# A change to a kernel

A Trainium2 kernel in raw Bass. Each change is traced through the code before it is run; then its result is given, and at the end why.

## The inputs

From the reference program:

~~~python
D_MODEL = 1024
BATCH = 1
SEQ = 256
DEPTH = 2
BLOCK = 128
HEAD_DIM = 64
N_HEADS_FOX = 16
N_HEADS_DIL = 16
WIDTH_FOX = N_HEADS_FOX * HEAD_DIM
WIDTH_DIL = N_HEADS_DIL * HEAD_DIM
DIL_PATTERNS = ((128, 1), (512, 4), (2048, 16))
N_HEADS_RET = 4
RET_QK_DIM = 256
RET_V_DIM = 512
RET_CHUNK = 128
ROT_BASE = 10000.0
EPS = 1e-6
NEG = -1e30
N_EVEN = (DEPTH + 1) // 2
N_ODD = DEPTH // 2
EVEN_IN = 4 * WIDTH_FOX + N_HEADS_FOX + 4 * WIDTH_DIL
EVEN_MIX = WIDTH_FOX + WIDTH_DIL
ODD_IN = 2 * N_HEADS_RET * RET_QK_DIM + 2 * N_HEADS_RET * RET_V_DIM
ODD_MIX = N_HEADS_RET * RET_V_DIM
f32 = jnp.float32
DEPTH_2 = 1
MIX_WIDTH = D_MODEL
SSM_WIDTH = MIX_WIDTH // 2
SSM_GROUP = 16
SSM_GROUPS = SSM_WIDTH // SSM_GROUP
SSM_STATE = 64
ATTN_WIDTH = MIX_WIDTH - SSM_WIDTH
N_Q_HEADS = ATTN_WIDTH // HEAD_DIM
N_KV_HEADS = 2
Q_PER_KV = N_Q_HEADS // N_KV_HEADS
KV_WIDTH = N_KV_HEADS * HEAD_DIM
IN_WIDTH = SSM_WIDTH + ATTN_WIDTH + 2 * KV_WIDTH
WINDOW = 128
NORM_EPS = 1e-6
def setup_inputs(seed=0):
    out = dict(first_inputs(seed))
    for name, value in second_inputs(seed + 1).items():
        if name != "x":
            out[name + "_2"] = value
    return out
def setup_inputs(seed=0):
    import zlib
    import numpy as np
    out = dict(_drawn_inputs(seed))
    spreads = {}
    factors = {'even_norm': 4.076,
     'ssm_lambda_re_2': 200.0,
     'b_glu_2': 5.949,
     'attn_sinks_2': 4.355,
     'odd_norm': 8.0,
     'ssm_lambda_im_2': 34.712,
     'ssm_log_dt_2': 36.872,
     'ssm_b_re_2': 47.72,
     'ssm_b_im_2': 48.4,
     'ssm_c_re_2': 48.368,
     'ssm_c_im_2': 48.184}
    for name, (base, spread) in spreads.items():
        noise = np.random.default_rng([zlib.crc32(name.encode()), seed]).standard_normal(out[name].shape)
        drawn = base * np.exp(spread * noise) if base else spread * noise
        out[name] = __import__('jax').numpy.asarray(drawn.astype(out[name].dtype))
    for name, factor in factors.items():
        out[name] = (out[name] * factor).astype(out[name].dtype)
    return out
~~~

## The kernel

This version passes the check below. Parts that the changes do not touch are left out, as marked.

~~~python
from contextlib import ExitStack
import numpy as np
import concourse.bass as bass
from concourse import mybir
F32 = mybir.dt.float32
F32R = mybir.dt.float32r
I32 = mybir.dt.int32
ACT = mybir.ActivationFunctionType
ALU = mybir.AluOpType
P = 128
S = 256
NB = S // P
D = 1024
KD = D // P
HD = 64
FOX_H = DIL_H = 16
EVEN_W = 1024
RET_H, RET_QK, RET_V = 4, 256, 512
SSM_W, SSM_G, SSM_N, SSM_C = 512, 32, 64, 16
ST = SSM_G * SSM_N // P
CT = SSM_W // P
SINK_H, KV_H = 8, 2
DFF = 2816
KF = DFF // P
ROPE_HALF = 8
EPS = 1e-6
# ... lines 27 to 38 stand in the diff
PI = float(np.float32(np.pi))
TWO_PI_1 = 6.28125
TWO_PI_2 = float(np.float32(np.float32((2 * np.pi - TWO_PI_1) * 2**21).round() / 2**21))
TWO_PI_3 = float(np.float32(2 * np.pi - TWO_PI_1 - TWO_PI_2))
# ... lines 43 to 45 left out
def constant_tables():
# ... lines 47 to 54 left out
    half = RET_QK // 2
# ... lines 56 to 99 left out
def build(nc, t):
# ... lines 101 to 103 left out
    with ExitStack() as ctx:
        sem = lambda name: ctx.enter_context(nc.semaphore(name))
        sb = lambda name, shape, dt=F32: ctx.enter_context(nc.sbuf_tensor(name, shape, dt))
        stage = sb("stage", [P, RING, UNIT])
        w_hi = sb("w_hi", [P, RING, UNIT], F32R)
# ... lines 109 to 116 stand in the diff
        b_turn = big[:, 0:4096].rearrange("p (s c t n) -> p s c t n", s=STEP, c=2, t=CT)
        b_pow = {k: big[:, at:at + 1024].rearrange("p (c n) -> p c n", c=2) for k, at in ((1, 6144), (2, 7168), (3, 4096))}
        c_pow = {k: big[:, at:at + 1024].rearrange("p (c n) -> p c n", c=2) for k, at in ((1, 5120), (2, 6144), (3, 7168), (4, 4096))}
        c_pow_moved = big[:, 5120:8192].rearrange("p (k c n) -> p k c n", k=3, c=2)
        mixed = sb("mixed", [P, NB, D])
# ... lines 122 to 132 left out
        ident = sb("ident", [P, P])
# ... lines 134 to 167 left out
        def over(name, at, shape, dt=F32):
            return nc.alloc_sbuf_tensor_at(name, shape, dt, offset=work_from + 4 * at)
        junk = over("junk", 10240, [P, NB, D])
        q0, k0, v0 = over("q0", 0, [P, 8, S]), over("k0", 2048, [P, 8, S]), over("v0", 4096, [P, NB, 1024])
        gate0 = [over("gate_a", 6144, [P, NB, 1024]), over("gate_b", 8192, [P, NB, 1024])]
# ... lines 173 to 177 left out
        y_lo = over("y_lo", 0, [P, 16, S], F32R)
# ... lines 179 to 182 left out
        qkv = over("qkv", 1024, [P, NB, SINK_H + 3 * KV_H, HD])
        K_AT, V_AT = SINK_H, SINK_H + 2 * KV_H
# ... lines 185 to 195 left out
        ps = ctx.enter_context(nc.psum_tensor("ps", [P, 8 * BANK], F32))
        def bank(b, width=BANK, at=0):
            return ps[:, b * BANK + at:b * BANK + at + width]
        landed = [sem(f"unit_landed_{i}") for i in range(RING)]
        hi_ready, lo_ready, lo_ready_pool, unit_used = sem("hi_ready"), sem("lo_ready"), sem("lo_ready_pool"), sem("unit_used")
        drained = [sem("chunk_drained_even"), sem("chunk_drained_odd")]
        x_in, x_rest_in, ident_in, rows_in, late_in, masks_in, wf_in, b_in_landed, c_in_landed, tables_in, params_in = sem("x_in"), sem("x_rest_in"), sem("ident_in"), sem("rows_in"), sem("late_in"), sem("masks_in"), sem("wf_in"), sem("b_in_landed"), sem("c_in_landed"), sem("tables_in"), sem("params_in")
        row_a_in, row_b_in, out_stored = sem("row_a_in"), sem("row_b_in"), sem("out_stored")
        fills = sem("fills")
        squared, rstd_ready, rstd_in_ready = sem("squared"), sem("rstd_ready"), sem("rstd_in_ready")
        diag_ready, row_done, row_taken, mixed_ready = sem("diag_ready"), sem("row_done"), sem("row_taken"), sem("mixed_ready")
        down_scaled, down_copied, block_done, block_squared, mix_block, block_mean = sem("down_scaled"), sem("down_copied"), sem("block_done"), sem("block_squared"), sem("mix_block"), sem("block_mean")
        turned, act_hi, act_lo = sem("turned"), sem("act_hi"), sem("act_lo")
        x_ready, h_ready, mix_gained = sem("x_ready"), sem("h_ready"), sem("mix_gained")
        dve_step, act_step, pool_step = sem("dve_step"), sem("act_step"), sem("pool_step")
        col_turned, col_ready = sem("col_turned"), sem("col_ready")
        ldt_ready, dt_ready, mdt_ready, mag_ready = sem("ldt_ready"), sem("dt_ready"), sem("mdt_ready"), sem("mag_ready")
        ang_ready, trig_ready = sem("ang_ready"), sem("trig_ready")
        b_wide_ready, b_turned, b_ready = sem("b_wide_ready"), sem("b_turned"), sem("b_ready")
        c_wide_ready, c_turned, c_ready = sem("c_wide_ready"), sem("c_turned"), sem("c_ready")
        wf_hi_ready, wf_lo_ready, f_done, f_abs, f_exp, f_ln = (sem(n) for n in ("wf_hi_ready", "wf_lo_ready", "f_done", "f_abs", "f_exp", "f_ln"))
        cum_ready, v_block_ready = sem("cum_ready"), sem("v_block_ready")
# ... lines 218 to 224 stand in the diff
        b_pow_ready, c_pow_ready, lag_done, lag_copied, lag_ready, fade_ready = (sem(n) for n in ("b_pow_ready", "c_pow_ready", "lag_done", "lag_copied", "lag_ready", "fade_ready"))
        gelu_hi_ready, gelu_ready, gelu_lo_ready = sem("gelu_hi_ready"), sem("gelu_ready"), sem("gelu_lo_ready")
        rope_ready, qk_turned, qk_ready = sem("rope_ready"), sem("qk_turned"), sem("qk_ready")
        ret_stats = sem("ret_stats")
        sink_sum, sink_exped, y_attn_ready = sem("sink_sum"), sem("sink_exped"), sem("y_attn_ready")
        sig_ready, ssm_out_ready = sem("sig_ready"), sem("ssm_out_ready")
        ff_raw_ready, silu_ready, ff_ready, ff_hi_ready, ff_lo_ready, ff_part = sem("ff_raw_ready"), sem("silu_ready"), sem("ff_ready"), sem("ff_hi_ready"), sem("ff_lo_ready"), sem("ff_part")
        def ffn_result(c, g):
            at = (4 * (c % 2) + 2 * g) * BANK
            return ps[:, at:at + 2 * BANK].rearrange("p (m v n) -> p m v n", m=2, v=2)
        def result(name, width=BANK):
            if name[0] == "down":
                at = (4 + 2 * name[1]) * BANK
                return ps[:, at:at + 2 * BANK].rearrange("p (b n) -> p b n", b=2)
            n = number[name]
            return ps[:, (n % 2) * 2 * BANK:(n % 2) * 2 * BANK + 2 * BANK].rearrange("p (b n) -> p b n", b=2)[:, :, 0:width]
        def chunk_done(eng, name):
            eng.wait_ge(unit_used, last_unit[name] + 1)
        def chunk_drained(eng, name):
            n = number[name]
# ... lines 245 to 251 stand in the diff
        lower_by_pool = [last_unit[v] + 1 + i for v in (("va", 1), ("vb", 1)) for i in range(3)]
        def wait_lower(eng, u):
            if u in lower_by_pool:
# ... lines 255 to 260 stand in the diff
            done = sum(copied_by_act(i) == copied_by_act(n) for i in range(n + 1))
            eng.wait_ge(prob_copied_act if copied_by_act(n) else prob_copied, done)
        def squared_count(i):
            return sum(2 * NB if n in SPLIT else NB for n in range(i + 1))
        w_even = t["even_w_in"].rearrange("(t p) n -> p t n", p=P)
        even_at = {"qa": 0, "ka": 1024, "va": 2048, "ga": 3072, "fa": 4096, "qb": 4112, "kb": 5136, "vb": 6160, "gb": 7184}
# ... lines 267 to 276 left out
        def unit_source(name, j):
# ... lines 278 to 286 left out
            if kind == "ffn":
                at = (j % 2) * DFF + c * 256
                return w_gu[:, (j // 2) * 4:(j // 2 + 1) * 4, at:at + 256]
            if kind in ("mix_attn", "mix_ssm"):
                at = CT if kind == "mix_attn" else 0
# ... lines 292 to 299 left out
        def _(sp_eng):
            def load_x(c, arrived):
                half = slice(c * 512, (c + 1) * 512)
                for b in range(NB):
                    sp_eng.dma_start(x[:, b, half], t["x"][b * P:(b + 1) * P, half]).then_inc(arrived, 16)
            load_x(0, x_in)
            for name, (first, units, per, _) in chunks.items():
                for j in range(units):
# ... lines 308 to 312 left out
                    if u == TABLES_AT:
                        for dst, src in ((rot[:], t["rot"]), (steps[:], t["steps"]), (decay, t["decay"])):
                            sp_eng.dma_start(dst, src).then_inc(late_in, 16)
                    if u >= RING:
                        wait_lower(sp_eng, u - RING)
                    dst = stage[:, u % RING, :].rearrange("p (t n) -> p t n", t=per)
                    sp_eng.dma_start(dst, unit_source(name, j)).then_inc(landed[u % RING], 16)
            for b in range(NB):
                for c in range(2):
                    half = slice(c * 512, (c + 1) * 512)
                    sp_eng.wait_ge(h_ready, NB + 2 * b + c + 1)
                    sp_eng.dma_start(t["out"][b * P:(b + 1) * P, half], x[:, b, half]).then_inc(out_stored, 16)
            sp_eng.wait_ge(out_stored, 16 * 2 * NB)
        @block.gpsimd
        def _(pool):
# ... lines 328 to 340 left out
            for dst, src in ((inv_freq[:], t["inv_freq"]), (parity[:], t["parity"])):
                pool.dma_start(dst, src).then_inc(tables_in, 16)
# ... lines 343 to 360 left out
            for i in range(2):
                for a in range(2):
                    dst = c_wide[i].rearrange("p (t a n) -> p t a n", t=CT, a=2)[:, :, a, :]
                    nc.gpsimd.tensor_scalar(dst, c_in[i][:], parity[:, a:a + 1], None, ALU.mult).then_inc(c_wide_ready, 1)
            def times_a(dst, src, tmp, conj):
                ar, ai = (sp[n][:].unsqueeze(2).to_broadcast([P, ST, 32]) for n in ("ar", "ai"))
                part = lambda v: v.rearrange("p (t n) -> p t n", t=ST)
# ... lines 368 to 375 left out
            def split_lo(i):
                u = lower_by_pool[i]
                pool.wait_ge(hi_ready, u + 1)
                nc.gpsimd.tensor_tensor(w_lo[:, u % RING, :], stage[:, u % RING, :], w_hi[:, u % RING, :].bitcast(F32), ALU.subtract).then_inc(lo_ready_pool, 1)
            def scale_gates(g):
                pool.wait_ge(inv_ready, g + 1)
                dst = gate0[g // 2][:, :, (g % 2) * 512:(g % 2) * 512 + 512].rearrange("p b (h d) -> p b h d", d=HD)
# ... lines 383 to 505 left out
        def _(act):
            next_unit = [0]
            def split_hi(until):
                for u in range(next_unit[0], min(until, n_units)):
# ... lines 510 to 512 left out
                    nc.scalar.activation(w_hi[:, u % RING, :], stage[:, u % RING, :], ACT.Copy).then_inc(hi_ready, 1)
# ... lines 514 to 521 left out
            def squares(i, src, junk, sums=sumsq):
                for b in range(NB):
                    nc.scalar.activation(junk(b), src(b), ACT.Square, accum_out=sums[:, 2 * i + b:2 * i + b + 1]).then_inc(squared, 1)
            def squares_half(i, c, src):
                half = slice(c * 512, (c + 1) * 512)
                squares(i, lambda b: src[:, b, half], lambda b: junk[:, b, half], (sumsq, sumsq_b)[c])
            def hi_of_turned(first, tiles, at, gain):
                for k in range(tiles):
                    act.wait_ge(turned, first + (k | 1) + 1)
                    nc.scalar.activation(act_t[:, at + k, :], ps[:, 4 * BANK + ((at + k) % 8) * S:4 * BANK + ((at + k) % 8 + 1) * S], ACT.Copy,
                                         scale=col[:, gain + k:gain + k + 1]).then_inc(act_hi, 1)
            def out_and_turn(kind, i, first, gain):
# ... lines 534 to 542 left out
                hi_of_turned(first + 4, 4, 4, gain + 4)
            def hi_of_ret(h):
                for b in range(2):
                    act.wait_ge(turned, 2 * KD + 8 + 2 * h + b + 1)
# ... lines 547 to 554 stand in the diff
            nc.scalar.activation(rstd_in_q[:], neg_half[:, 0:NB], ACT.Copy)
            act.wait_ge(col_ready, 1)
            hi_of_turned(0, 4, 0, COL_EVEN)
            split_hi(2)
# ... lines 559 to 572 left out
            for half, kind in enumerate(("ga", "gb")):
                for c in range(2):
# ... lines 575 to 580 left out
                    if (kind, c) == ("gb", 0):
                        act.wait_ge(wf_in, 16)
                        act.wait_ge(fills, 1)
                        nc.scalar.activation(wf_hi[:], wf[:], ACT.Copy).then_inc(wf_hi_ready, 1)
            act.wait_ge(f_abs, 1)
            nc.scalar.activation(gate_f[:, 2], gate_f[:, 1], ACT.Exp).then_inc(f_exp, 1)
            act.wait_ge(f_exp, 1)
# ... lines 588 to 605 stand in the diff
                        if part:
                            act.wait_ge(c_pow_ready, 1)
                        for i in range(4):
                            nc.scalar.activation(b_turn[:, 2 * part + i // 2, i % 2], bank(4 + i).rearrange("p (t n) -> p t n", t=CT), ACT.Copy).then_inc(b_ready, 1)
                for c in range(2):
# ... lines 611 to 617 left out
                    for b in range(NB - c):
                        ins = nc.scalar.activation(v0[:, b, c * 512:(c + 1) * 512], result((v, c))[:, b, :], ACT.Copy, scale=rstd[:, b:b + 1])
                    ins.then_inc(drain_sem((v, c)), 1)
                for n in range(16 * half + 2, 16 * half + 16):
                    if copied_by_act(n - 2):
                        copy_prob_act(n - 2)
# ... lines 624 to 632 stand in the diff
                    ahead((kind, c))
            act.wait_ge(lag_done, 1)
            for q in range(4):
                r = slice(32 * q, 32 * q + 32)
                nc.scalar.activation(lag[r, :, :, r].rearrange("p s t n -> p t s n"), ps[r, 7 * BANK:8 * BANK].rearrange("p (t s n) -> p t s n", t=CT, s=STEP),
                                     ACT.Copy).then_inc(lag_copied, 1)
# ... lines 639 to 673 left out
            for b in range(NB):
                heads = result(("skv", 0), 256)[:, b, :].rearrange("p (h d) -> p h d", d=HD)
# ... lines 676 to 682 left out
            nc.scalar.activation(k_t[:], bank(1).rearrange("p (k n) -> p k n", k=2), ACT.Copy).then_inc(qk_ready, 1)
            act.wait_ge(qk_turned, 3)
            nc.scalar.activation(q_t[:, 2:4, :].rearrange("p m n -> p (m n)"), bank(3), ACT.Copy).then_inc(qk_ready, 1)
# ... lines 686 to 719 left out
            for c in range(2):
                for b in range(NB):
                    act.wait_ge(mixed_ready, 2 * c + b + 1)
                    half = slice(c * 512, (c + 1) * 512)
                    nc.scalar.activation(junk[:, b, half], mixed[:, b, half], ACT.Square, scale=D**-0.5, accum_out=(sumsq, sumsq_b)[c][:, 12 + b:13 + b]).then_inc(squared, 1)
# ... lines 725 to 728 left out
            def ff_hi_of(c):
                act.wait_ge(ff_ready, c + 1)
                nc.scalar.activation(ff_hi[:, 2 * c:2 * c + 2, :], ff_val[:, c % 2, :].rearrange("p (k n) -> p k n", k=2), ACT.Copy).then_inc(ff_hi_ready, 1)
            for c in range(11):
                ahead(("ffn", c))
                for g in range(2):
                    act.wait_ge(unit_used, last_unit[("ffn", c)] + g)
                    nc.scalar.activation(ff_raw[:, c % 2, g, :].rearrange("p (m n) -> p m n", m=2), ffn_result(c, g)[:, :, 1, :], ACT.Copy).then_inc(ff_part, 1)
# ... lines 737 to 756 left out
        def _(dve):
            next_unit = [0]
            def split_lo(until):
                for u in range(next_unit[0], min(until, n_units)):
# ... lines 761 to 763 left out
                    nc.vector.tensor_tensor(w_lo[:, u % RING, :], stage[:, u % RING, :], w_hi[:, u % RING, :].bitcast(F32), ALU.subtract).then_inc(lo_ready, 1)
# ... lines 765 to 785 left out
            def lo_of_turned(n_hi, tiles, at, gain, lo_at):
                for k in range(tiles):
                    dve.wait_ge(act_hi, n_hi + (k | 1) + 1)
                    src = ps[:, 4 * BANK + ((at + k) % 8) * S:4 * BANK + ((at + k) % 8 + 1) * S]
                    STT(act_t[:, lo_at + k, :], src, col[:, gain + k:gain + k + 1], act_t[:, at + k, :].bitcast(F32), ALU.mult, ALU.subtract).then_inc(act_lo, 1)
# ... lines 791 to 798 stand in the diff
                    TT(y_lo[:, 4 * h + 2 * b:4 * h + 2 * b + 2, :], bank(ODD_TURN_BANKS[2 * h + b]).rearrange("p (k n) -> p k n", k=2),
                       ret_hi[:, b, h, :, :].bitcast(F32), ALU.subtract).then_inc(act_lo, 1)
            nc.vector.memset(half_pi[:], PI / 2)
# ... lines 802 to 864 left out
            for c in range(1, 4):
                if c == 3:
                    split_lo(last_unit[("gb", 1)] - 1)
                    dve.wait_ge(wf_hi_ready, 1)
                    TT(wf_lo[:], wf[:], wf_hi[:].bitcast(F32), ALU.subtract).then_inc(wf_lo_ready, 1)
# ... lines 870 to 892 left out
            def take_heads(name, dst, c):
# ... lines 894 to 896 left out
                for pair in range(2):
                    ins = TT(dst[:, 4 * c + 2 * pair:4 * c + 2 * pair + 2, :], result((name, c))[:, pair, :].rearrange("p (m n) -> p m n", m=2),
# ... lines 899 to 901 left out
            take_heads("qa", q0, 1)
            dve.wait_ge(c_turned, 1)
            nc.vector.tensor_copy(c_both[:, 0, :], bank(4))
# ... lines 905 to 913 stand in the diff
                    dve.wait_ge(forget_bias_ready, n // 4 + 1)
                    bias1, bias0 = forget_bias[:, n, :], forget_bias0[:, n, :]
                else:
                    bias1, bias0 = neg_bias[:, table, :], neg_bias[:, table, P:S]
                if table == 2:
                    big = neg_sink[:, n - 32:n - 31]
                ttr(dst[:, 0:256], src[:, 0:256], bias1, 1.0, big, ALU.add, ALU.min, neg_max[:, 1, n:n + 1])
# ... lines 921 to 961 stand in the diff
                        ahead((kind, 0))
                    else:
                        split_lo(chunks[(kind, 1)][0] + 6 + AHEAD)
                        dve.wait_ge(unit_used, chunks[(kind, 1)][0] + 6)
                        lo_of_turned(n_hi, 4, 0, gain, KD)
                        ahead((kind, 1))
# ... lines 968 to 974 stand in the diff
            lo_of_turned(KD + 12, 4, 4, COL_ODD + 4, KD + 4)
            dve.wait_ge(rstd_ready, 2)
            spread(rstd[:, 2:4])
# ... lines 978 to 981 left out
            for kind, dst in (("rq", q1), ("rk", k1)):
                for c in range(2):
                    ahead((kind, c))
                    chunk_done(dve, (kind, c))
                    for hh in range(2):
                        h = 2 * c + hh
                        src = result((kind, c))[:, hh, :].rearrange("p (e n) -> p e n", e=2)
# ... lines 989 to 1006 left out
            def ret_center(h):
                dve.wait_ge(ret_pv, h + 1)
                for b in range(NB):
                    nc.vector.bn_stats(stats[:, b, :], bank(RET_OUT_BANKS[b])).then_inc(ret_stats, 1)
# ... lines 1011 to 1018 left out
            def ret_gate(h):
# ... lines 1020 to 1022 left out
                for b in range(NB):
                    dst, own = gate1[:, b, h * RET_V:(h + 1) * RET_V], v1[:, b, h * RET_V:(h + 1) * RET_V]
# ... lines 1025 to 1053 left out
            TS(rstd_in_q[:], rstd_in[:], -(HD**-0.5), None, ALU.mult).then_inc(rstd_in_ready, 1)
            spread(rstd_in)
            def ssm_drive(ct):
                src, w = drive[:, ct], slice(4 * ct, 4 * ct + 4)
                a, b = ssm_a[:, ct], ssm_b[:, ct]
                TT(a, src, cos_t[:, w, :].unsqueeze(1).to_broadcast([P, 2, 4, NC]), ALU.mult)
                TT(b, src, sin_t[:, w, :].unsqueeze(1).to_broadcast([P, 2, 4, NC]), ALU.mult).then_inc(drive_read, 1)
                dve.wait_ge(drive_read, ct + 1)
                TT(a[:, 0], a[:, 0], b[:, 1], ALU.add)
                TT(a[:, 1], a[:, 1], b[:, 0], ALU.subtract).then_inc(v_ready, 1)
# ... lines 1064 to 1114 left out
            dve.wait_ge(exped, 40)
            then(TT(den[:, :, 32:40], den[:, :, 32:40], sink_exp[:], ALU.add))
            then(nc.vector.reciprocal(inv_den[:, :, 32:40], den[:, :, 32:40]))
            dve.wait_ge(pv_done, 40)
# ... lines 1119 to 1123 left out
            for ct in range(CT):
                dve.wait_ge(gelu_ready, ct + 1)
                TT(gelu_lo[:, ct, :], y_ssm[ct], gelu_hi[:, ct, :].bitcast(F32), ALU.subtract).then_inc(gelu_lo_ready, 1)
# ... lines 1127 to 1183 left out
            def ff_lo_of(c):
                dve.wait_ge(ff_hi_ready, c + 1)
                TT(ff_lo[:, 2 * c:2 * c + 2, :], ff_val[:, c % 2, :].rearrange("p (k n) -> p k n", k=2), ff_hi[:, 2 * c:2 * c + 2, :].bitcast(F32),
                   ALU.subtract).then_inc(ff_lo_ready, 1)
# ... lines 1188 to 1203 left out
            for b in range(NB):
# ... lines 1205 to 1208 left out
                for c in range(2):
                    half = slice(c * 512, (c + 1) * 512)
                    STT(x[:, b, half], down_out[:, b, half], rstd[:, 16 + b:17 + b], x[:, b, half], ALU.mult, ALU.add).then_inc(h_ready, 1)
        @block.tensor
        def _(pe):
            mm = nc.tensor.matmul
            def turn_rows(src, kts, at, first_kt=0):
                for k in range(kts):
                    for b in range(NB):
                        o = 4 * BANK + ((at + k) % 8) * S + b * P
                        ins = nc.tensor.transpose(ps[:, o:o + P], src(b, first_kt + k), ident[:])
                    ins.then_inc(turned, 1)
            def row_of_diag():
                row_done_count[0] += 1
                pe.wait_ge(diag_ready, row_done_count[0])
                for b in range(NB):
                    ins = mm(bank(4, P, b * P), ones[:], diag[:, b, :], start=True, stop=True)
# ... lines 1226 to 1242 stand in the diff
                    pe.wait_ge(act_lo, 2 * KD + 8 + 2 * (h - 1))
                for i in range(2 * h, 2 * h + 2):
                    for kk in range(2):
                        for b in range(NB):
                            o = ODD_TURN_BANKS[i] * BANK + kk * S + b * P
                            k = 2 * i + kk
                            ins = nc.tensor.transpose(ps[:, o:o + P], gate1[:, b, k * P:(k + 1) * P], ident[:])
                    ins.then_inc(turned, 1)
            def start_chunk(name):
                n = number[name]
                if n >= 2:
                    pe.wait_ge(drained[n % 2], n // 2)
# ... lines 1255 to 1282 left out
            def channels_unit(name, j, k_tiles, columns, there=always):
                hi, lo = unit_of(name, j)
                out = [result(name)[:, m // 2, (m % 2) * S:(m % 2 + 1) * S] for m in range(4)]
                ks = range(2 * j, 2 * j + 2)
                for i, k in enumerate(ks):
                    there[0](k)
                    for m in range(4):
                        mm(out[m], columns(hi[:, i, :], m), act_t[:, k, :], start=(k == 0 and m % 2 == 0), stop=False, skip_group_check=True)
                for i, k in enumerate(ks):
                    there[1](k)
                    for m in range(4):
                        mm(out[m], columns(hi[:, i, :], m), act_t[:, KD + k, :], start=False, stop=False, skip_group_check=True)
                lower_there(name, j)
                for i, k in enumerate(ks):
                    for m in range(4):
                        ins = mm(out[m], columns(lo[:, i, :], m), act_t[:, k, :], start=False, stop=(k == k_tiles - 1), skip_group_check=True)
                ins.then_inc(unit_used, 1)
# ... lines 1300 to 1314 left out
            x_hi = lambda k: act_t[:, k, :]
            x_lo = lambda k: act_t[:, KD + k, :]
            plain = lambda w, m: w[:, m * P:(m + 1) * P]
# ... lines 1318 to 1321 left out
            def channels(name, columns=plain, there=always):
                start_chunk(name)
                for j in range(chunks[name][1]):
                    channels_unit(name, j, KD, columns, there)
            def after_lo(count):
                return lambda k: pe.wait_ge(act_hi, count + k + 1), lambda k: pe.wait_ge(act_lo, count + k + 1)
# ... lines 1328 to 1334 left out
            nc.tensor.transpose(ps[:, 0:N_ROWS], rows[0:N_ROWS, :], ident[0:N_ROWS, 0:N_ROWS]).then_inc(col_turned, 1)
# ... lines 1336 to 1363 left out
            for name in (("ka", 0), ("ka", 1)):
                channels(name)
            def scores_of_pair(n, qs, ks):
                if n >= 2:
                    pe.wait_ge(scored, n)
                for at, width, tok in ((0, S, slice(P, S)), (2 * P, P, slice(0, P))):
                    even = mm(bank(0, width, at), qs[0][:, tok], ks[0][:, 0:width], start=True, stop=True)
# ... lines 1371 to 1405 stand in the diff
                tokens((v, 0))
                start_chunk((v, 1))
                for j in range(4):
                    if j == 3:
                        for name in ((v, 0), (("qa", "qb")[half], 1), (("ka", "kb")[half], 0), (("ka", "kb")[half], 1)):
                            chunk_drained(pe, name)
                        scores_of_pair(16 * half, (q_of(0), q_of(1)), (k_of(0), k_of(1)))
                    tokens_unit((v, 1), j, x_hi, x_lo, KD)
                def values_there():
                    chunk_drained(pe, (v, 1))
# ... lines 1416 to 1426 stand in the diff
                    pe.wait_ge(b_ready, 4)
                for i in range(4):
                    for ct in range(CT):
                        ins = nc.tensor.transpose(bank(4 + i, P, ct * P), b_pow[2 * part + i // 2][:, i % 2, ct * P:(ct + 1) * P], ident[:])
# ... lines 1431 to 1439 stand in the diff
                    start_chunk(name)
                    for j in range(8):
                        late(c, j)
                        if (c, j) == (1, 6):
# ... lines 1444 to 1452 stand in the diff
                if j == 1:
                    chunk_drained(pe, ("even_out", 1))
                    turn_x(4)
                if j == 3:
                    row_of_diag()
                channels_unit(("rq", 0), j, KD, pairs, after_lo(KD + 8))
# ... lines 1459 to 1484 left out
            def ret_values_of(h):
# ... lines 1486 to 1493 left out
                mm(bank(hi_rows), e[:, 2 * P:3 * P], v1[:, 1, vv], start=False, stop=True).then_inc(ret_pv, 1)
# ... lines 1495 to 1560 left out
            for m in range(KV_H):
                for b in range(NB):
                    ins = nc.tensor.transpose(bank(1, P, m * S + b * P), heads_of(b, K_AT + 2 * m), ident[:])
            ins.then_inc(qk_turned, 1)
            for m in range(2, 4):
                for b in range(NB):
# ... lines 1567 to 1582 stand in the diff
            def mix_part(kind, c, at, there=always):
                start_chunk((kind, c))
                for j in range(2):
                    tokens_unit((kind, c), j, lambda k: x_hi(at + k), lambda k: x_lo(at + k), CT, there)
# ... lines 1587 to 1616 left out
            for b in range(NB):
                keep_busy((6, 3)[b], (7, 0)[b])
                for k in range(KD):
# ... lines 1620 to 1623 left out
                    if b == 1:
                        ins.then_inc(turned, 1)
# ... lines 1626 to 1682 left out
~~~

## The check

Each version is built for the chip and then run in the instruction-level simulator with its race detector on. The run must end, and the outputs must be finite and agree with the reference within bounds. A version can fail by a data race, a semaphore race, a deadlock, NaN or inf, wrong values, a read of memory that it has not written, or a refusal by the build. The simulator fills memory that was never written with NaN and refuses most reads of bytes that still belong to an earlier tile.

## Change 1, to the kernel above

~~~diff
--- before.py
+++ after.py
@@ -27,12 +27,13 @@
 NEG = 1e30
 BANK = 512
 RING = 4
+SLOTS = 5
 UNIT = 1024
 STEP = 4
 NC = S // STEP
 AHEAD = 3
 DOWN_LAST = 3
-COPIED_BY_ACT = (0, 2, 6, 10)
+COPIED_BY_ACT = (1, 5, 9, 13)
 MASKS_AT, TABLES_AT = 20, 42
 FORGET_AT, PARAMS_AT = 5, 12
 WARM_BEFORE, WARM_BEHIND = 8, 6
@@ -109,8 +110,8 @@
         w_lo = sb("w_lo", [P, RING, UNIT], F32R)
         x = sb("x", [P, NB, D])
         act_t = sb("act_t", [P, 16, S], F32R)
-        prob = sb("prob", [P, 3, 384])
-        prob_t = sb("prob_t", [P, 2, 384])
+        prob_slots = sb("prob_slots", [P, SLOTS, 384])
+        prob, prob_t = prob_slots[:, 0:3, :], prob_slots[:, 3:5, :]
         big = sb("big", [P, 8192])
         forget_bias = big[:, 0:4096].rearrange("p (h k) -> p h k", h=FOX_H)
         forget_bias0 = big[:, 4096:6144].rearrange("p (h k) -> p h k", h=FOX_H)
@@ -218,7 +219,7 @@
         cum_stored, cum_spread, forget_bias_ready = sem("cum_stored"), sem("cum_spread"), sem("forget_bias_ready")
         scores, scored, exped, prob_turned, pv_done = (sem(n) for n in ("scores", "scored", "exped", "prob_turned", "pv_done"))
         prob_copied, prob_copied_act = sem("prob_copied"), sem("prob_copied_act")
-        inv_ready, gate_scaled, heads_out = sem("inv_ready"), sem("gate_scaled"), sem("heads_out")
+        inv_ready, gate_scaled, gate_copied, heads_out = sem("inv_ready"), sem("gate_scaled"), sem("gate_copied"), sem("heads_out")
         wave_ready, wave_sin = sem("wave_ready"), sem("wave_sin")
         ret_scores, ret_decayed, ret_pv, ret_var, ret_scale, ret_centered, ret_out = (sem(n) for n in ("ret_scores", "ret_decayed", "ret_pv", "ret_var", "ret_scale", "ret_centered", "ret_out"))
         drive_done, drive_read, v_ready, scan_done, state_ready, y_done = (sem(n) for n in ("drive_done", "drive_read", "v_ready", "scan_done", "state_ready", "y_done"))
@@ -245,7 +246,7 @@
             eng.wait_ge(drained[n % 2], n // 2 + 1)
         def drain_sem(name):
             return drained[number[name] % 2]
-        EVEN_TURN_BANKS, ODD_TURN_BANKS = (4, 5, 2, 3, 4, 5, 6, 7), (4, 5, 6, 7, 4, 5, 6, 7)
+        GATE_TURN_BANKS, ODD_TURN_BANKS = (7, 7, 4, 5, 7, 7, 4, 5), (4, 5, 6, 7, 4, 5, 6, 7)
         RET_STEPS = [("rv", c) for c in range(4)] + [("rg", c) for c in range(4)]
         RET_SCORE_BANKS, RET_OUT_BANKS = (4, 7), (5, 6)
         SPLIT = (1, 2, 6, 8)
@@ -255,6 +256,9 @@
                 eng.wait_ge(lo_ready_pool, lower_by_pool.index(u) + 1)
             else:
                 eng.wait_ge(lo_ready, sum(i not in lower_by_pool for i in range(u + 1)))
+        def head_gates(i):
+            at = (i // 2) % 2 * 512 + i % 2 * 256
+            return gate0[i // 4][:, :, at:at + 256]
         def copied_by_act(n):
             return n >= FOX_H + DIL_H or n % 16 in COPIED_BY_ACT
         def wait_copied(eng, n):
@@ -547,8 +551,11 @@
                     nc.scalar.activation(ret_hi[:, b, h, :, :], bank(ODD_TURN_BANKS[2 * h + b]).rearrange("p (k n) -> p k n", k=2), ACT.Copy).then_inc(act_hi, 1)
             def hi_of_wide(parts):
                 for i in parts:
-                    act.wait_ge(turned, KD + i + 1)
-                    nc.scalar.activation(act_t[:, 2 * i:2 * i + 2, :], bank(EVEN_TURN_BANKS[i]).rearrange("p (k n) -> p k n", k=2), ACT.Copy).then_inc(act_hi, 1)
+                    act.wait_ge(heads_out, i + 1)
+                    nc.scalar.activation(act_t[:, 2 * i:2 * i + 2, :], head_gates(i), ACT.Copy).then_inc(act_hi, 1)
+            def copy_gates(i):
+                act.wait_ge(turned, KD + i + 1)
+                nc.scalar.activation(head_gates(i), bank(GATE_TURN_BANKS[i]).rearrange("p (k n) -> p k n", k=2), ACT.Copy).then_inc(gate_copied, 1)
             act.dma_start(ident[:], t["ident"]).then_inc(ident_in, 16)
             act.dma_start(rows[0:N_ROWS, :], t["vectors"]).then_inc(rows_in, 16)
             act.wait_ge(fills, 1)
@@ -588,18 +595,18 @@
             nc.scalar.activation(gate_f[:, 3], gate_f[:, 2], ACT.Ln, bias=1.0).then_inc(f_ln, 1)
             def exponentials(n):
                 act.wait_ge(scored, n + 1)
-                e = prob[:, n % 3, :]
+                e = prob_slots[:, n % SLOTS, :]
                 nc.scalar.activation(e[:, 0:256], e[:, 0:256], ACT.Exp, bias=neg_max[:, 1, n:n + 1], scale=-1.0, accum_out=den[:, 1, n:n + 1])
                 nc.scalar.activation(e[:, 256:384], e[:, 256:384], ACT.Exp, bias=neg_max[:, 0, n:n + 1], scale=-1.0,
                                      accum_out=den[:, 0, n:n + 1]).then_inc(exped, 1)
             def copy_prob_act(n):
                 act.wait_ge(prob_turned, n + 1)
-                if n >= 2:
-                    act.wait_ge(pv_done, n - 1)
-                nc.scalar.activation(prob_t[:, n % 2, :], bank(2 + n % 2, 384), ACT.Copy).then_inc(prob_copied_act, 1)
+                nc.scalar.activation(prob_slots[:, n % SLOTS, :], bank(2 + n % 2, 384), ACT.Copy).then_inc(prob_copied_act, 1)
             for half in range(2):
                 v = "va" if half == 0 else "vb"
                 if half == 1:
+                    copy_gates(2)
+                    copy_gates(3)
                     for part in range(2):
                         ahead((("qb", "kb")[part], 1))
                         act.wait_ge(b_turned, part + 1)
@@ -624,9 +631,19 @@
                     exponentials(n)
                     if n == 16 * half + 2:
                         ahead((v, 1))
-            hi_of_wide(range(4))
+                    if n % 16 in (11, 13):
+                        copy_gates(4 * half + (n % 16 - 11) // 2)
+                    if n in (20, 23):
+                        hi_of_wide([(n - 20) // 3])
+                if copied_by_act(16 * half + 14):
+                    copy_prob_act(16 * half + 14)
+                if copied_by_act(16 * half + 15):
+                    copy_prob_act(16 * half + 15)
+            hi_of_wide(range(2, 6))
+            copy_gates(6)
+            copy_gates(7)
             split_hi(chunks[("even_out", 0)][0] + 4)
-            hi_of_wide(range(4, 8))
+            hi_of_wide(range(6, 8))
             out_and_turn("even_out", 1, KD + 8, COL_ODD)
             for kind, n in (("rq", 2), ("rk", 2)):
                 for c in range(n):
@@ -791,8 +808,7 @@
             def lo_of_wide(parts):
                 for i in parts:
                     dve.wait_ge(act_hi, KD + i + 1)
-                    TT(y_lo[:, 2 * i:2 * i + 2, :], bank(EVEN_TURN_BANKS[i]).rearrange("p (k n) -> p k n", k=2), act_t[:, 2 * i:2 * i + 2, :].bitcast(F32),
-                       ALU.subtract).then_inc(act_lo, 1)
+                    TT(y_lo[:, 2 * i:2 * i + 2, :], head_gates(i), act_t[:, 2 * i:2 * i + 2, :].bitcast(F32), ALU.subtract).then_inc(act_lo, 1)
             def lo_of_ret(h):
                 for b in range(2):
                     dve.wait_ge(act_hi, 2 * KD + 8 + 2 * h + b + 1)
@@ -905,9 +921,9 @@
             TS(c_both[:, 1, :], bank(5), -1.0, None, ALU.mult).then_inc(c_ready, 1)
             def score_max(n, table):
                 dve.wait_ge(scores, n + 1)
-                if n >= 3:
-                    dve.wait_ge(prob_turned, n - 2)
-                src, dst = bank(n % 2), prob[:, n % 3, :]
+                if n >= SLOTS:
+                    dve.wait_ge(pv_done, n - SLOTS + 1)
+                src, dst = bank(n % 2), prob_slots[:, n % SLOTS, :]
                 big = 3e38
                 ttr = nc.vector.tensor_tensor_reduce
                 if table == 0:
@@ -921,41 +937,40 @@
                 ttr(dst[:, 256:384], src[:, 256:384], bias0, 1.0, big, ALU.add, ALU.min, neg_max[:, 0, n:n + 1]).then_inc(scored, 1)
             def copy_prob(n):
                 dve.wait_ge(prob_turned, n + 1)
-                if n >= 2:
-                    dve.wait_ge(pv_done, n - 1)
-                nc.vector.tensor_copy(prob_t[:, n % 2, :], bank(2 + n % 2, 384)).then_inc(prob_copied, 1)
+                nc.vector.tensor_copy(prob_slots[:, n % SLOTS, :], bank(2 + n % 2, 384)).then_inc(prob_copied, 1)
             def invert(g):
                 dve.wait_ge(exped, 8 * g + 8)
                 nc.vector.reciprocal(inv_den[:, :, 8 * g:8 * g + 8], den[:, :, 8 * g:8 * g + 8]).then_inc(inv_ready, 1)
-            def gate_heads(g):
-                dve.wait_ge(pv_done, 8 * g + 8)
-                dve.wait_ge(gate_scaled, g + 1)
-                o = ps[:, (4 + 2 * (g % 2)) * BANK:(6 + 2 * (g % 2)) * BANK].rearrange("p (b n) -> p b n", b=2)
-                dst = gate0[g // 2][:, :, (g % 2) * 512:(g % 2) * 512 + 512]
-                TT(dst, o, dst, ALU.mult).then_inc(heads_out, 1)
+            def gate_heads(i):
+                dve.wait_ge(pv_done, 4 * i + 4)
+                dve.wait_ge(gate_copied, i + 1)
+                o = bank(4 + i % 4).rearrange("p (k n) -> p k n", k=2)
+                TT(head_gates(i), o, head_gates(i), ALU.mult).then_inc(heads_out, 1)
             for half in range(2):
                 if half == 1:
+                    gate_heads(2)
+                    gate_heads(3)
                     for c in range(2):
                         take_heads("qb", q0, c)
                 for c in range(2):
                     take_heads(("ka", "kb")[half], k0, c)
                 v = (("va", "vb")[half], 1)
                 split_lo(last_unit[v] + 1)
-                for i in range(16 + 4):
+                for i in range(16 + 2):
                     n = 16 * half + i
                     if i < 16:
                         score_max(n, half)
                     if i == 1:
                         chunk_done(dve, v)
                         TS(v0[:, 1, 512:1024], result(v)[:, 1, :], rstd[:, 1:2], None, ALU.mult).then_inc(v_block_ready, 1)
-                    if 2 <= i < 18 and not copied_by_act(n - 2):
-                        copy_prob(n - 2)
-                    if i % 8 == 1 and i >= 9:
-                        invert((n - 9) // 8)
-                    if i % 8 == 3 and i >= 11:
-                        if n == 35:
-                            lo_of_wide(range(1))
-                        gate_heads((n - 11) // 8)
+                    if i >= 3 and i % 2 == 1:
+                        for m in (n - 3, n - 2):
+                            if not copied_by_act(m):
+                                copy_prob(m)
+                    if i == 9 or i == 16:
+                        invert(2 * half + i // 16)
+                    if i in (13, 15):
+                        gate_heads(4 * half + (i - 13) // 2)
             def out_and_turn(kind, n_hi, gain):
                 for c in range(2):
                     if c == 0:
@@ -968,7 +983,10 @@
                     chunk_done(dve, (kind, c))
                     dst = x[:, :, c * 512:(c + 1) * 512]
                     TT(dst, result((kind, c)), dst, ALU.add).then_inc(drain_sem((kind, c)), 1)
-            lo_of_wide(range(1, 4))
+            lo_of_wide(range(0, 3))
+            gate_heads(6)
+            gate_heads(7)
+            lo_of_wide(range(3, 4))
             split_lo(chunks[("even_out", 0)][0] + 4)
             lo_of_wide(range(4, 8))
             out_and_turn("even_out", KD + 8, COL_ODD)
@@ -1226,17 +1244,18 @@
                 ins.then_inc(row_done, 1)
             row_done_count = [0]
             turn_x = lambda first: turn_rows(lambda b, k: x[:, b, k * P:(k + 1) * P], 4, first, first)
-            def turn_wide(parts):
-                for i in parts:
-                    pe.wait_ge(heads_out, i // 2 + 1)
-                    if i == 4:
-                        pe.wait_ge(act_lo, KD + 2)
-                    for kk in range(2):
-                        for b in range(NB):
-                            o = EVEN_TURN_BANKS[i] * BANK + kk * S + b * P
-                            k = 2 * i + kk
-                            ins = nc.tensor.transpose(ps[:, o:o + P], gate0[k // 8][:, b, (k % 8) * P:(k % 8 + 1) * P], ident[:])
-                    ins.then_inc(turned, 1)
+            def turn_gates(i):
+                pe.wait_ge(gate_scaled, i // 2 + 1)
+                if GATE_TURN_BANKS[i] == 7:
+                    pe.wait_ge(gate_copied, i)
+                else:
+                    pe.wait_ge(heads_out, i)
+                for kk in range(2):
+                    for b in range(NB):
+                        o = GATE_TURN_BANKS[i] * BANK + kk * S + b * P
+                        at = (i // 2) % 2 * 512 + (2 * (i % 2) + kk) * P
+                        ins = nc.tensor.transpose(ps[:, o:o + P], gate0[i // 4][:, b, at:at + P], ident[:])
+                ins.then_inc(turned, 1)
             def turn_ret(h):
                 pe.wait_ge(ret_out, h + 1)
                 if h >= 2:
@@ -1371,35 +1390,61 @@
                     odd = mm(bank(1, width, at), qs[1][:, tok], ks[1][:, 0:width], start=True, stop=True)
                 even.then_inc(scores, 1)
                 odd.then_inc(scores, 1)
-            def attend(first, heads, q_of, k_of, v_of, scores_made=0, between=lambda i, part: None, values_there=lambda: None):
-                for i in range(scores_made - 2, heads + 1):
+            TURNED_PART_AT = (P, 2 * P, 0)
+            def turn_prob(n):
+                pe.wait_ge(exped, n + 1)
+                if n >= 2:
+                    wait_copied(pe, n - 2)
+                for part in range(3):
+                    at = TURNED_PART_AT[part]
+                    ins = nc.tensor.transpose(bank(2 + n % 2, P, at), prob_slots[:, n % SLOTS, part * P:(part + 1) * P], ident[:])
+                ins.then_inc(prob_turned, 1)
+            def values_of_two(n, v_of):
+                for m in range(n, n + 2):
+                    wait_copied(pe, m)
+                i = n // 4
+                if n % 4 == 0 and i >= 4:
+                    pe.wait_ge(heads_out, i - 3)
+                if n % 8 == 4 and n // 8 % 2 == 1:
+                    pe.wait_ge(gate_copied, i - 1)
+                out = [bank(4 + i % 4, S, (n // 2) % 2 * S)[m * HD:(m + 1) * HD, :] for m in range(2)]
+                e = [prob_slots[:, (n + m) % SLOTS, :] for m in range(2)]
+                for m in range(2):
+                    mm(out[m], v_of(n % 16 + m, 0), e[m][:, 0:S], start=True, stop=False, skip_group_check=True)
+                for m in range(2):
+                    mm(out[m][:, P:S], v_of(n % 16 + m, 1), e[m][:, S:S + P], start=False, stop=True, skip_group_check=True).then_inc(pv_done, 1)
+            def attend_gated(first, q_of, k_of, v_of, values_there, behind_last):
+                for i in range(0, 18, 2):
+                    n = first + i
+                    if i + 2 < 16:
+                        scores_of_pair(n + 2, (q_of(i + 2), q_of(i + 3)), (k_of(i + 2), k_of(i + 3)))
+                    if i == 2:
+                        values_there()
+                    if i == 16:
+                        behind_last()
+                    if i >= 2:
+                        values_of_two(n - 2, v_of)
+                    if i < 16:
+                        turn_prob(n)
+                        turn_prob(n + 1)
+                    if i in (8, 10):
+                        turn_gates(first // 4 + (i - 8) // 2)
+            def attend(first, heads, q_of, k_of, v_of, between):
+                for i in range(-2, heads + 1):
                     if i % 2 == 0 and i + 2 < heads:
                         scores_of_pair(first + i + 2, (q_of(i + 2), q_of(i + 3)), (k_of(i + 2), k_of(i + 3)))
-                    between(i, 0)
-                    if i == 0:
-                        values_there()
                     if 0 <= i < heads:
-                        n = first + i
-                        pe.wait_ge(exped, n + 1)
-                        if n >= 2:
-                            wait_copied(pe, n - 2)
-                        for part in range(3):
-                            ins = nc.tensor.transpose(bank(2 + n % 2, P, part * P), prob[:, n % 3, part * P:(part + 1) * P], ident[:])
-                        ins.then_inc(prob_turned, 1)
+                        turn_prob(first + i)
                     if i >= 1:
                         n = first + i - 1
-                        g = n // 8
-                        if n % 8 == 0 and 2 <= g < 4:
-                            pe.wait_ge(heads_out, g - 1)
                         wait_copied(pe, n)
-                        e = prob_t[:, n % 2, :]
+                        e = prob_slots[:, n % SLOTS, :]
                         col_at = (n % 8) * HD
-                        out = 4 + 2 * (g % 2)
-                        mm(bank(out + 1, HD, col_at), e[:, 0:P], v_of(i - 1, 0), start=True, stop=False)
-                        mm(bank(out + 1, HD, col_at), e[:, P:2 * P], v_of(i - 1, 1), start=False, stop=True)
-                        mm(bank(out, HD, col_at), e[:, 2 * P:3 * P], v_of(i - 1, 0), start=True, stop=True).then_inc(pv_done, 1)
-                    between(i, 1)
-            def values_and_attention(half):
+                        mm(bank(5, HD, col_at), e[:, P:2 * P], v_of(i - 1, 0), start=True, stop=False)
+                        mm(bank(5, HD, col_at), e[:, 2 * P:3 * P], v_of(i - 1, 1), start=False, stop=True)
+                        mm(bank(4, HD, col_at), e[:, 0:P], v_of(i - 1, 0), start=True, stop=True).then_inc(pv_done, 1)
+                    between(i)
+            def values_and_attention(half, behind_last):
                 rows_of = lambda i: slice((i % 2) * HD, (i % 2 + 1) * HD)
                 q_of, k_of = lambda i: q0[rows_of(i), i // 2, :], lambda i: k0[rows_of(i), i // 2, :]
                 v = ("va", "vb")[half]
@@ -1416,11 +1461,16 @@
                     pe.wait_ge(v_block_ready, half + 1)
                     if half == 1:
                         pe.wait_ge(b_ready, 8)
-                attend(16 * half, 16, q_of, k_of, lambda i, b: v0[:, b, i * HD:(i + 1) * HD], 2, values_there=values_there)
+                attend_gated(16 * half, q_of, k_of, lambda i, b: v0[:, b, i * HD:(i + 1) * HD], values_there, behind_last)
             pe.wait_ge(c_ready, 1)
-            values_and_attention(0)
+            def first_of_qb():
+                start_chunk(("qb", 0))
+                channels_unit(("qb", 0), 0, KD, plain)
+            values_and_attention(0, first_of_qb)
+            turn_gates(2)
+            turn_gates(3)
             def turn_b(part):
-                pe.wait_ge(heads_out, 2)
+                pe.wait_ge(heads_out, 4)
                 pe.wait_ge(b_wide_ready, 2)
                 pe.wait_ge(b_pow_ready, 2 * part + 1)
                 if part:
@@ -1431,9 +1481,13 @@
                 ins.then_inc(b_turned, 1)
             for part, kind in enumerate(("qb", "kb")):
                 for c in range(2):
-                    channels((kind, c))
+                    if (kind, c) == ("qb", 0):
+                        for j in range(1, 4):
+                            channels_unit((kind, c), j, KD, plain)
+                    else:
+                        channels((kind, c))
                 turn_b(part)
-            values_and_attention(1)
+            values_and_attention(1, lambda: None)
             def wide_out(kind, lo_before, hi_of, late=lambda c, j: None):
                 for c in range(2):
                     name = (kind, c)
@@ -1444,9 +1498,11 @@
                             chunk_drained(pe, (kind, 0))
                             turn_x(0)
                         tokens_unit(name, j, hi_of, lambda k: y_lo[:, k, :], 16, (lambda k: pe.wait_ge(act_hi, lo_before + k // 2 + 1), lambda k: pe.wait_ge(act_lo, lo_before + k // 2 + 1)))
-            pe.wait_ge(heads_out, 3)
-            turn_wide(range(4))
-            wide_out("even_out", KD, x_hi, lambda c, j: turn_wide(range(2 * j + 2, 2 * j + 4)) if c == 0 and j in (1, 2) else None)
+            def turn_last_gates(c, j):
+                if (c, j) == (0, 1):
+                    turn_gates(6)
+                    turn_gates(7)
+            wide_out("even_out", KD, x_hi, turn_last_gates)
             pairs = lambda w, m: w[:, (m // 2) * RET_QK:(m // 2 + 1) * RET_QK].rearrange("p (n e) -> p e n", e=2)[:, m % 2, :]
             start_chunk(("rq", 0))
             for j in range(4):
@@ -1567,16 +1623,16 @@
                     ins = q_pair(m, b)
             ins.then_inc(qk_turned, 1)
             pe.wait_ge(qk_ready, 1)
-            def ssm_between(i, part):
-                if part == 1 and i < 0:
+            def ssm_between(i):
+                if i < 0:
                     ssm_lags(i + 4)
-                if part == 1 and i == 0:
+                if i == 0:
                     pe.wait_ge(qk_ready, 2)
-                if part == 1 and i in (1, 3, 5):
+                if i in (1, 3, 5):
                     ssm_states(i // 2)
             rows_of = lambda i: slice((i % 2) * HD, (i % 2 + 1) * HD)
             attend(32, 8, lambda i: q_t[rows_of(i), i // 2, :], lambda i: k_t[rows_of(i), i // 4, :],
-                   lambda i, b: qkv[:, b, V_AT + i // 4, :], 0, ssm_between)
+                   lambda i, b: qkv[:, b, V_AT + i // 4, :], ssm_between)
             ssm_states(3)
             pe.wait_ge(y_attn_ready, 1)
             turn_rows(lambda b, k: y_attn[:, b, k * P:(k + 1) * P], 4, 0)
~~~

### Trace

1. Hunks in order.
   - `SLOTS = 5`; `COPIED_BY_ACT` becomes (1, 5, 9, 13).
   - `prob` and `prob_t` become views of `prob_slots` [P, 5, 384]. The byte count is unchanged (3+2 rows).
   - New semaphore `gate_copied`; `GATE_TURN_BANKS` replaces `EVEN_TURN_BANKS`; new view `head_gates`.
   - Scalar engine: `hi_of_wide` reads `head_gates` from SBUF after `heads_out`; `copy_gates` moves PSUM to `gate0`; `exponentials` and `copy_prob_act` use slot n%5.
   - Vector engine: `score_max` waits `pv_done`; copies go in pairs; `gate_heads` runs per four heads; `lo_of_wide` reads SBUF.
   - Tensor engine: `turn_gates`, `turn_prob`, `values_of_two`, `attend_gated`, a narrower `attend`; unit 0 of `("qb", 0)` moves before the last values; `turn_b` waits `heads_out` 4; `wide_out` gets `turn_last_gates`.

2. Layout of a turned probability. `score_max` puts token block 1 against 256 keys in 0:256 and block 0 against 128 keys in 256:384. `TURNED_PART_AT = (P, 2 * P, 0)` gives block 0/key 0 at 0, block 1/key 0 at 128, block 1/key 1 at 256. `e[m][:, 0:S]` with `v_of(.., 0)` covers all tokens for key block 0, and `e[m][:, S:S + P]` adds key block 1 into `out[m][:, P:S]`. The narrower `attend` uses e[P:2P] and e[2P:3P] in bank 5 and e[0:P] in bank 4, the same mapping. Correct.

3. Do the start flags in `values_of_two` destroy a partial sum? The Trainium skill's PSUM page says a start clears bits over the whole bank, on the written quadrants. m=0 writes partitions 0–63 and m=1 writes 64–127, so their quadrants differ. The pair at column 256 starts only after the pair at column 0 has finished its accumulation in program order; only bits are cleared, not data. Both matmuls have K=128, so no two row tiles meet in the bank. Closed.

4. Slot reuse. `score_max(n)` waits `pv_done` ≥ n-4, so values n-5 have finished reading the slot. The copy rewrites slot n%5 after `prob_turned` ≥ n+1, so the transposes have read it. For n=5: `pv_done` ≥ 1. For n=32: ≥ 28, slot 2. Values 31 were finished before `gate_heads(7)`, which waits 32.

5. Can the attention loop lock? Trip i=2: `scores_of_pair(4)` needs `scored` 4. `values_of_two(0)` needs copy 0 (Vector i=3) and copy 1 (Scalar n=3); both need turns made at trip 0. Trip i=4: `scores_of_pair(6)` needs `score_max(5)`, which needs `pv_done` 1, given at trip 2. In general trip n needs `pv_done` ≥ n-3, and trip n-2 gave n-2. Last: trip 16 needs copies 14 and 15, made at Vector i=17 by `for m in (n - 3, n - 2)`. Scalar copies 1, 5, 9, 13 at n=3, 7, 11, 15. `wait_copied` counts agree.

6. Gates in half 0. `invert(0)` at Vector i=9 needs `exped` 8. Its pair copies 6 and 7 use turns from trip 6. Tensor trip 8 ends with `turn_gates(0)`, waiting `gate_scaled` 1. Scalar `copy_gates(0)` at n=11 needs `scored` 12, and `score_max(11)` needs `pv_done` 7, given at trip 8. `turn_gates(1)` at trip 10 reuses bank 7 after `gate_copied` 1. `values_of_two(12)` writes bank 7 after `gate_copied` ≥ i-1 = 2, supplied at n=13. `gate_heads(0)` at i=13 needs `gate_copied` 1; `gate_heads(1)` at i=15 needs 2. No cycle.

7. Is the view right? `head_gates(i)` is columns (i%4)*256 of `gate0[i // 4]`. `turn_gates` reads that same region and leaves [channel, kk, token] in its bank; the copy keeps this order. `bank(4 + i % 4)` holds pair (n//2)%2 at column 256·pair with two heads over 128 partitions, so pair equals kk. `act_t[:, 2i + kk]` receives channels of tile 2i+kk. Scaling by the inverse denominator happens token-major before the turn. Correct.

8. The early `("qb", 0)` unit. Values `("va", 1)` must lie in banks 2 and 3, since the scores write 0 and 1 while it accumulates; the next chunk therefore takes banks 0 and 1. Are scores 14 and 15 still being read there? `turn_prob(15)` waited `exped` 16, behind `scored` 16. Closed. Its lower part belongs to `lower_by_pool`. The Pool call order is left out; `invert(1)` at i=16 waits for `exped` 16 and stands behind `gate_heads(0)` and `gate_heads(1)`, which need Pool only for `gate_scaled` 1, so a Pool stream that scales first still advances.

9. Between halves. `turn_gates(2)` needs `heads_out` 2. `turn_gates(3)` needs `heads_out` 3, one more than bank 5 requires. Does that lock? `gate_heads(2)` waits `gate_copied` 3; `copy_gates(2)` waits `turned` KD+3, already given. It moves. `gate_heads(3)` then follows `copy_gates(3)`. `turn_b` waits `heads_out` 4, which covers value reads of banks 4–7 and, through `gate_copied` 4, the gate reads of 4 and 5.

10. Half 1. `values_there` waits `b_ready` 8 before bank 4 is written. `turn_gates(4)` uses bank 7 with `gate_copied` 4. `values_of_two(28)` waits `heads_out` 4 and `gate_copied` 6. Both are supplied, by `gate_heads(3)` and by the copy at n=29.

11. `hi_of_wide([0])` at n=20 overwrites `act_t` tiles 0–1, which were x. Does a projection still read them? The Scalar engine has passed `scored` 21, behind `scores` from `scores_of_pair(20)`, issued after `tokens_unit((v, 1), 3)`. The TensorE page says matmuls complete in program order. Closed. `y_lo` covers `q0` and `k0`; the Vector engine passed `scores` 32 before `lo_of_wide(0)`.

12. Tail. Scalar: `hi_of_wide(2..5)` needs `heads_out` 6, reached at Vector i=15. Vector: `lo_of_wide(0..2)` needs `act_hi` KD+3, then `gate_heads(6)` needs `gate_copied` 7. Tensor: unit j=0 needs only KD+1 and a Pool-lowered unit, then `turn_gates(6)` (`heads_out` 6), `turn_gates(7)` (`heads_out` 7). `copy_gates(6)` gives `gate_heads(6)`, which releases turn 7, copy 7, `gate_heads(7)`. Unit j=3 needs `act_lo` KD+4 from `lo_of_wide(3)`, behind it. No cycle. `turned` still reaches KD+8 before `turn_x(0)`, whose banks 4 and 5 are free after `act_hi` KD+8.

13. Last block. `attend` at trip i needs `score_max(n + 1)` with `pv_done` ≥ n-3; trip i-1 gave n-1. Retention reads through the old names precede the new scores in Tensor order; its other lines are left out, as are any further waits on `heads_out`, whose final count is now 8.

14. Operands: `gate_heads` has one PSUM input, and the gate copies write fp32 to SBUF, so engine rules hold. `gate_copied`, `heads_out`, `turned` and `pv_done` each have one incrementing engine in the printed lines.

15. No fault is met. The riskiest new access is the shared use of bank 7 by gate turns and values 12–15 and 28–31, closed by `pe.wait_ge(gate_copied, i - 1)`. The residual risk is in left-out Pool and retention lines. The forecast is a pass.

Verdict before the run: it passes the check (chance of passing: 82 in 100).

### Result

The version failed with a data race.

~~~text
PsumBankConflict: PSUM bank conflict (core 0): DVE READ(ps) and the earlier PE WRITE(ps) both use PSUM bank 3, partitions 0-31, and nothing orders them: the earlier instruction is PE instruction #751 and engine DVE is only synchronized with PE instructions through #741.
Prior Instruction I-4351 :  PE Matmult out=[dt.float32@ps_set+1536:[[4096, 128], [1, 128]]] in=[dt.float32@ident_set:[[128, 128], [1, 128]], dt.float32@prob_slots_set+640:[[1920, 128], [1, 128]]] start_tensor_calc=True stop_tensor_calc=True is_transpose=True tile_size=(128, 128) tile_position=(0, 0)  update:S[prob_turned]++1
Current Instruction I-2374 : DVE TensorScalarPtr wait:S[unit_used]>=40 out=[dt.float32@v0_52_set+1536:[[2048, 128], [1, 512]]] in=[dt.float32@ps_set+1536:[[4096, 128], [1, 512]], dt.float32@rstd_set+1:[[18, 128], [1, 1]]] op0=AluOpType.mult reverse0=False op1=AluOpType.bypass reverse1=False apply_transpose=False is_tensor_scalar_addr=False is_scalar_tensor_tensor=False is_tensor_tensor_scan=False negate_second_output=False  update:S[v_block_ready]++1
~~~

## Trying a fix

DVE's read is `TS(v0[:, 1, 512:1024], ...)`: `ps` offset 1536 starts bank 3. PE instruction #751 is `turn_prob(1)`, part 2: `prob_slots` offset 640 is slot 1, column 256, and `TURNED_PART_AT[2]` is 0. DVE's `unit_used` wait covers PE only through #741, the finished `("va", 1)` sum. Trip 0 of `attend_gated` turns 0 and 1 into banks 2 and 3, while `if i == 2:` delays `values_there` until trip 2; the old `attend` called it at trip 0, before turning. A repair can hold PE behind `chunk_drained` and `v_block_ready` before either turn. A later DVE wait would read overwritten sums. Moving the shared call mends bank 2 and half 1 as well. The early `("qb", 0)` unit is already ordered behind `exped` 16.

~~~diff
--- before.py
+++ after.py
@@ -1419,5 +1419,5 @@
                     if i + 2 < 16:
                         scores_of_pair(n + 2, (q_of(i + 2), q_of(i + 3)), (k_of(i + 2), k_of(i + 3)))
-                    if i == 2:
+                    if i == 0:
                         values_there()
                     if i == 16:
~~~

Both readers of the value chunk now precede the first turn in banks 2 and 3, in both halves. The earlier wait should not lock: Vector reaches `v_block_ready` after two score maxima, whose scores were issued during unit 3, and `b_ready` 8 needs turns issued before half 1 and `c_pow_ready` 1. No count or space changes. The remaining risk is a second fault in left-out Pool lines or waits on the renumbered `heads_out`; a pass is likely. Chance of passing: 84 in 100.

The patched version passed the check.

The run confirms that the earlier `values_there` removes the conflict and brings no lock in the simulator; the patched version was not run on a chip. It cures the fault. It gives up letting the first two turns of each half go ahead of the value drains. That bank 2 needed mending follows from the print: Scalar's loop over n starts at `16 * half + 2` directly behind its drain, so its first two exponentials of each half come before the drain. The printed code shows no place with this fault beyond banks 2 and 3 in both halves.

## Why change 1 failed

The deciding rule, that two engines must be ordered on one bank and quadrant, comes from the Trainium skill's PSUM page. Before the change the waits in `values_there` gave that order. `exped` alone does not, since the score maxima that release it come before the drain. By that page a chip is exposed too, to a collision or to values overwritten before they are read (not run).

The trace in hindsight. Step 5 ran trip 0 for locks only: "both need turns made at trip 0". It never asked what banks 2 and 3 still held when those turns wrote them. Step 8 had the fact that the `("va", 1)` values lie in these banks, but applied it only to the next chunk's banks. Step 10 looked at `values_there` for bank 4 and `b_ready` alone.

Step 1 did not record that the call moved to a later trip, and no step asked whether `exped` alone protected the first turns.

Step 15 is therefore false both in "No fault is met" and in naming bank 7 as the riskiest access. It also placed the residual risk in left-out lines and forecast a pass, while the fault lay in printed lines. The slot, lock and layout counts in steps 2 to 6 stand on recount, and the patched version passed with those lines as they were.

To carry over. When a change moves a call that holds waits to a later trip, list every access now issued before it, and check that each conflicting access by another engine, to the same bytes or to the same PSUM bank and quadrant, is ordered by a wait that counts that access or an instruction ordered behind it, not one issued just before it.
